# A change to a kernel

A Trainium2 kernel in Tile. Each change is traced through the code before it is run; then its result is given, and at the end why.

## The inputs

From the reference program:

~~~python
D_MODEL = 1024
BATCH = 1
SEQ = 2048
DEPTH = 1
GRID_W = 64
HEAD_DIM = 64
NA_HEADS = D_MODEL // 256
NA_WIDTH = NA_HEADS * HEAD_DIM
NA_KR_MAX = 8
NA_KC = 16
MLA_HEADS = D_MODEL // 128
MLA_NOPE = 64
MLA_ROPE = 32
MLA_V = 64
MLA_Q_RANK = 384
MLA_KV_RANK = 256
MLA_WIDTH = MLA_HEADS * MLA_V
ROPE_THETA = 10000.0
Q_BLOCK = 128
CONV_WIDTH = D_MODEL // 4
CONV_K = 3
D_MIX = NA_WIDTH + MLA_WIDTH + CONV_WIDTH
D_IN = 3 * NA_WIDTH + MLA_Q_RANK + MLA_KV_RANK + MLA_ROPE + 3 * CONV_WIDTH
OUT_GROUPS = D_MIX // HEAD_DIM
D_FF = -(-8 * D_MODEL // (3 * 256)) * 256
EPS = 1e-6
kernel_name = 'hybrid_na_mla_shortconv_encoder'
_drawn_inputs = setup_inputs
def setup_inputs(seed: int = 0) -> dict:
    key = jax.random.key(seed)
    ks = jax.random.split(key, 24)
    f32 = jnp.float32
    def dense(k, shape, fan_in, mult=1.0):
        return jax.random.normal(k, shape, f32) * (mult * fan_in ** -0.5)
    def gain(k, shape):
        return 1.0 + 0.05 * jax.random.normal(k, shape, f32)
    def small(k, shape, s):
        return s * jax.random.normal(k, shape, f32)
    L = DEPTH
    return {
        'x': jax.random.normal(ks[0], (BATCH, SEQ, D_MODEL), f32),
        'c': jax.random.normal(ks[1], (BATCH, D_MODEL), f32),
        'positions': jnp.broadcast_to(jnp.arange(SEQ, dtype=jnp.int32), (BATCH, SEQ)),
        'norm1_g': gain(ks[2], (L, D_MODEL)),
        'norm2_g': gain(ks[3], (L, D_MODEL)),
        'w_ada': dense(ks[4], (L, D_MODEL, 6 * D_MODEL), D_MODEL, 0.5),
        'b_ada': small(ks[5], (L, 6 * D_MODEL), 0.02),
        'w_in': dense(ks[6], (L, D_MODEL, D_IN), D_MODEL),
        'na_q_g': gain(ks[7], (L, HEAD_DIM)),
        'na_k_g': gain(ks[8], (L, HEAD_DIM)),
        'na_rpb': small(ks[9], (L, NA_HEADS, 2 * NA_KR_MAX - 1, 2 * NA_KC - 1), 0.05),
        'mla_q_a_g': gain(ks[10], (L, MLA_Q_RANK)),
        'mla_kv_a_g': gain(ks[11], (L, MLA_KV_RANK)),
        'mla_w_uq': dense(ks[12], (L, MLA_Q_RANK, MLA_HEADS * (MLA_NOPE + MLA_ROPE)), MLA_Q_RANK),
        'mla_w_ukv': dense(ks[13], (L, MLA_KV_RANK, MLA_HEADS * (MLA_NOPE + MLA_V)), MLA_KV_RANK),
        'mla_qn_g': gain(ks[14], (L, MLA_NOPE)),
        'mla_kn_g': gain(ks[15], (L, MLA_NOPE)),
        'mla_qr_g': gain(ks[16], (L, MLA_ROPE)),
        'mla_kr_g': gain(ks[17], (L, MLA_ROPE)),
        'conv_w': dense(ks[18], (L, CONV_K, CONV_WIDTH), CONV_K),
        'conv_b': small(ks[19], (L, CONV_WIDTH), 0.02),
        'out_norm_g': gain(ks[20], (L, D_MIX)),
        'w_out': dense(ks[21], (L, D_MIX, D_MODEL), D_MIX),
        'w_gu': dense(ks[22], (L, D_MODEL, 2 * D_FF), D_MODEL),
        'w_down': dense(ks[23], (L, D_FF, D_MODEL), D_FF),
    }
def setup_inputs(seed=0):
    import zlib
    import numpy as np
    out = dict(_drawn_inputs(seed))
    spreads = {}
    factors = {'norm1_g': 3.715,
     'norm2_g': 4.034,
     'na_q_g': 8.0,
     'na_k_g': 8.0,
     'na_rpb': 8.0,
     'mla_q_a_g': 8.0,
     'mla_kv_a_g': 5.076,
     'mla_qn_g': 8.0,
     'mla_kn_g': 8.0,
     'mla_qr_g': 8.0,
     'mla_kr_g': 8.0,
     'conv_b': 64.0,
     'out_norm_g': 4.079}
    for name, (base, spread) in spreads.items():
        noise = np.random.default_rng([zlib.crc32(name.encode()), seed]).standard_normal(out[name].shape)
        drawn = base * np.exp(spread * noise) if base else spread * noise
        out[name] = __import__('jax').numpy.asarray(drawn.astype(out[name].dtype))
    for name, factor in factors.items():
        out[name] = (out[name] * factor).astype(out[name].dtype)
    return out
~~~

## The kernel

This version passes the check below. Parts that the changes do not touch are left out, as marked.

~~~python
# ... lines 1 to 5 stand in the diff
from concourse import mybir
from concourse.masks import make_identity
from concourse._compat import with_exitstack
F32 = mybir.dt.float32
F32R = mybir.dt.float32r
BF16 = mybir.dt.bfloat16
I32 = mybir.dt.int32
# ... lines 13 to 15 left out
ET = mybir.EngineType
PSUM = bass.MemoryType.PSUM
DRAM = bass.MemoryType.DRAM
P = 128
T = 2048
D = 1024
KD = D // P
CH = 512
NCH = T // CH
NTT = CH // P
HD = 64
NAH = 4
MH = 8
NOPE = 64
ROPE = 32
QKD = NOPE + ROPE
QR = 384
KVR = 256
# ... lines 34 to 41 left out
C_N1 = 56
C_N2 = 64
# ... lines 44 to 53 left out
RWIN = [(0, 11), (4, 15), (12, 15), (20, 12)]
CWIN = [(0, 24), (8, 32), (24, 32), (40, 24)]
# ... lines 56 to 66 left out
def encoder_trunk(ctx: ExitStack, tc: tile.TileContext, x, cols, pos, inv, rg, ind, sel, b_ada, w_ada, w_adat, crow, w_in,
                  nbias, w_uq, w_ukv, w_out, w_gu, w_down, out, dbg=None):
    nc = tc.nc
    v, s, g, pe = nc.vector, nc.scalar, nc.gpsimd, nc.tensor
    dma = nc.sync.dma_start
    const = ctx.enter_context(tc.tile_pool(name="const", bufs=1))
# ... lines 73 to 79 left out
    qrh, qrl = scratch([MH * ROPE, T], "qrh"), scratch([MH * ROPE, T], "qrl")
    knh, knl = scratch([MH * NOPE, T], "knh"), scratch([MH * NOPE, T], "knl")
    krh, krl = scratch([ROPE + 1, T], "krh"), scratch([ROPE, T], "krl")
# ... lines 83 to 91 left out
    ones_f = const.tile([P, P], F32, name="ones_f")
# ... lines 93 to 97 left out
    a1 = const.tile([P, KD], F32, name="a1")
    b1 = const.tile([P, KD], F32, name="b1")
    a2 = const.tile([P, KD], F32, name="a2")
    b2 = const.tile([P, KD], F32, name="b2")
    g1b = const.tile([P, D], F32, name="g1b")
    g2b = const.tile([P, D], F32, name="g2b")
    gnq = const.tile([P, 1], F32, name="gnq")
    v.tensor_scalar(gnq, colt[:, C_NQ:C_NQ + 1], HD ** -0.5, None, ALU.mult)
    cact = const.tile([P, KD], F32, name="cact")
    s.activation(cact, colt[:, C_C:C_C + KD], AF.Silu)
    def rstd(dst, ssq, n, inv_n):
        g.tensor_scalar(dst, ssq, inv_n, EPS, ALU.mult, ALU.add)
        g.tensor_tensor(out=dst, in0=dst, in1=mh[:, 0:1].broadcast_to([P, n]), op=ALU.pow)
# ... lines 111 to 128 stand in the diff
        def bank_tp():
            return banks["tp"].tile([P, CH], F32, name="tp")
        def rstd_n(dst, ssq, n, inv_n):
            t = small.tile([P, 32], F32, name="nt")
            u = small.tile([P, 32], F32, name="nu")
            v.tensor_scalar(t[:, :n], ssq, inv_n, EPS, ALU.mult, ALU.add)
            s.activation(u[:, :n], t[:, :n], AF.Sqrt)
            v.reciprocal(u[:, :n], u[:, :n])
            w = small.tile([P, 32], F32, name="nw")
            v.tensor_tensor(out=w[:, :n], in0=u[:, :n], in1=u[:, :n], op=ALU.mult)
# ... lines 139 to 145 stand in the diff
                for k in range(2):
                    ck = cact[:, k0 + k:k0 + k + 1]
                    if k0 + k == 0:
                        v.tensor_scalar(acc, wt[:, k], ck, None, ALU.mult)
                    else:
                        v.scalar_tensor_tensor(acc, wt[:, k], ck, acc, ALU.mult, ALU.add)
            return acc
        def ada_load(i, f):
            wts = []
            for e in range(2):
                wt = ada.tile([P, D], F32, name="wt")
                r0 = (2 * i + e) * D + f * P
                dma(wt, w_adat[r0:r0 + P])
                wts.append(wt)
            return wts
        def ada_cols(i, f, wts, a_, b_, gcol):
            su = small.tile([P, 2], F32, name="su")
            for e, wt in enumerate(wts):
                v.scalar_tensor_tensor(wt, wt, 1.0, cb, ALU.mult, ALU.mult, accum_out=su[:, e:e + 1])
            b0 = C_BADA + 3 * i * KD + f
            v.tensor_tensor(out=b_[:, f:f + 1], in0=su[:, 0:1], in1=colt[:, b0:b0 + 1], op=ALU.add)
            v.scalar_tensor_tensor(a_[:, f:f + 1], su[:, 1:2], 1.0, colt[:, b0 + KD:b0 + KD + 1], ALU.add, ALU.add)
            v.tensor_tensor(out=a_[:, f:f + 1], in0=a_[:, f:f + 1], in1=colt[:, gcol + f:gcol + f + 1], op=ALU.mult)
        def ada_rows(dst, c0, j):
# ... lines 170 to 178 stand in the diff
        kta = tabs.tile([P, NT, ROPE], F32, name="kta")
        ktb = tabs.tile([P, NT, ROPE], F32, name="ktb")
        def rope_tables():
# ... lines 182 to 192 stand in the diff
            ang = tm.tile([P, NT, 16], F32, name="ang", tag="qn")
            v.tensor_tensor(out=ang, in0=posf[:, :, None].broadcast_to([P, NT, 16]),
                            in1=invt[:, None, :].broadcast_to([P, NT, 16]), op=ALU.mult)
            rn = tm.tile([P, NT, 16], F32, name="rn", tag="qrp")
            v.tensor_scalar(rn, ang, 1.0 / (2.0 * math.pi), MAGIC, ALU.mult, ALU.add)
            v.tensor_scalar(rn, rn, MAGIC, None, ALU.subtract)
            c_1 = 6.28125
            rest = 2.0 * math.pi - c_1
# ... lines 201 to 218 left out
        def split_w(raw, kk, n, eng=v):
            hi = wh.tile([P, 2, CH], F32R, name="whi")
            lo = wh.tile([P, 2, CH], F32R, name="wlo")
            s.activation(hi[:, :kk, :n], raw[:, :kk, :n], AF.Copy)
            eng.tensor_tensor(out=lo[:, :kk, :n], in0=raw[:, :kk, :n], in1=hi[:, :kk, :n].bitcast(F32),
                              op=ALU.subtract)
            return hi, lo
        def load_raw(parts):
            raw = wr.tile([P, 2, CH], F32, name="raw")
# ... lines 228 to 252 stand in the diff
            for t in range(NTT):
                pe.transpose(out=tp[:w, t * P:(t + 1) * P], in_=src(t), identity=ident)
            return tp
        def split_scaled(tp, hi, lo, gcol, w=P):
            s.activation(hi, tp, AF.Copy, scale=gcol)
            v.scalar_tensor_tensor(lo, tp, gcol, hi.bitcast(F32), ALU.mult, ALU.subtract)
        def cols_of(w, c0, n):
            return lambda k0, kk: [(0, n, w[k0 * P:(k0 + kk) * P, c0:c0 + n])]
        def load_x(c):
            xt = []
            for t in range(NTT):
                xx = xp.tile([P, D], F32, name="xx")
                dma(xx, x[c * CH + t * P:c * CH + (t + 1) * P, :])
                xt.append(xx)
            return xt
        def stats_x(xt):
            ssx = small.tile([P, NTT], F32, name="ssx")
            for t in range(NTT):
                junk = junkp.tile([P, D], BF16, name="junk")
                s.activation(junk, xt[t], AF.Square, accum_out=ssx[:, t:t + 1])
            rx = small.tile([P, NTT], F32, name="rx")
            rstd_n(rx, ssx, NTT, 1.0 / D)
            return rx
        def scale_x(xt, rx, c0=0, c1=D):
            for t in range(NTT):
                v.tensor_scalar(xt[t][:, c0:c1], xt[t][:, c0:c1], rx[:, t:t + 1], None, ALU.mult)
        def flip_x(xt, f):
            return transposes(lambda t: xt[t][:, f * P:(f + 1) * P], P)
        def modulate(tp, hT, f, eng):
            th = hp.tile([P, CH], F32R, name="hh")
            tl = hp.tile([P, CH], F32R, name="hl")
            s.activation(th, tp, AF.Identity, scale=a1[:, f:f + 1], bias=b1[:, f:f + 1])
            hf = junkp.tile([P, CH], F32, name="hf", bufs=2)
# ... lines 286 to 295 stand in the diff
            for t in range(NTT):
                junk = junkp.tile([P, D], BF16, name="junk")
                v.tensor_copy(cq[:, t], ps[t][:, :QR])
                s.activation(junk[:, :QR], cq[:, t], AF.Square, accum_out=ss[:, t:t + 1])
            rs = small.tile([P, NTT], F32, name="rsq")
            rstd_n(rs, ss, NTT, 1.0 / QR)
            for t in range(NTT):
                v.tensor_scalar(cq[:, t], cq[:, t], rs[:, t:t + 1], None, ALU.mult)
# ... lines 304 to 319 stand in the diff
                junk = junkp.tile([P, D], BF16, name="junk")
                v.tensor_copy(ckv[:, t], ps[t][:, :NKV])
                s.activation(junk[:, :KVR], ckv[:, t, :KVR], AF.Square, accum_out=ss[:, t:t + 1])
                s.activation(junk[:, KVR:NKV], ckv[:, t, KVR:], AF.Square,
                             accum_out=ss[:, NTT + t:NTT + t + 1])
            rs = small.tile([P, 2 * NTT], F32, name="rsk")
            rstd_n(rs[:, :NTT], ss[:, :NTT], NTT, 1.0 / KVR)
            rstd_n(rs[:, NTT:], ss[:, NTT:], NTT, 1.0 / ROPE)
            for t in range(NTT):
                v.tensor_scalar(ckv[:, t, :KVR], ckv[:, t, :KVR], rs[:, t:t + 1], None, ALU.mult)
                v.tensor_scalar(ckv[:, t, KVR:], ckv[:, t, KVR:], rs[:, NTT + t:NTT + t + 1], None, ALU.mult)
            kr = tm.tile([P, NTT, ROPE], F32, name="kr")
            kr2 = tm.tile([P, NTT, ROPE], F32, name="kr2")
            tsl = slice(c * NTT, (c + 1) * NTT)
            krn = ckv[:, :, KVR:]
            v.tensor_tensor(out=kr, in0=krn, in1=kta[:, tsl], op=ALU.mult)
            v.tensor_tensor(out=kr2[:, :, 0:16], in0=krn[:, :, 16:32], in1=ktb[:, tsl, 0:16], op=ALU.mult)
            v.tensor_tensor(out=kr2[:, :, 16:32], in0=krn[:, :, 0:16], in1=ktb[:, tsl, 16:32], op=ALU.mult)
            v.tensor_tensor(out=kr, in0=kr, in1=kr2, op=ALU.add)
            return ckv, kr
        def t_ckv(c, a):
# ... lines 341 to 359 stand in the diff
            ss = small.tile([P, NTT, 8], F32, name="ssn")
            for t in range(NTT):
                s.activation(qk[:, t], ps[t], AF.Copy)
                sq = junkp.tile([P, CH], F32, name="sq", bufs=2)
                s.activation(sq, qk[:, t], AF.Square)
                v.reduce_sum(ss[:, t], sq.rearrange("p (h d) -> p h d", d=HD), axis=AX.X)
            rs = small.tile([P, NTT, 8], F32, name="rsn")
            rstd_n(rs.rearrange("p a b -> p (a b)"), ss.rearrange("p a b -> p (a b)"), NTT * 8, 1.0 / HD)
            for t in range(NTT):
                qv = qk[:, t].rearrange("p (h d) -> p h d", d=HD)
                (v if t < 2 else g).tensor_tensor(out=qv, in0=qv, in1=rs[:, t, :, None].broadcast_to([P, 8, HD]),
# ... lines 371 to 380 stand in the diff
                if j < 2:
                    tv = tp.rearrange("p (r a b) -> p a r b", a=4, b=16)
                    ehv = eh.rearrange("p (a r b) -> p a r b", a=4, b=16)
                    s.activation(ehv, tv, AF.Copy, scale=gnq)
                    tg = junkp.tile([P, CH], F32, name="hf", bufs=2)
                    v.tensor_scalar(tg.rearrange("p (a r b) -> p a r b", a=4, b=16), tv, gnq, None, ALU.mult)
                    g.tensor_tensor(out=el, in0=tg, in1=eh.bitcast(F32), op=ALU.subtract)
                else:
                    split_scaled(tp, eh, el, colt[:, C_NK:C_NK + 1])
# ... lines 390 to 399 stand in the diff
            for i, (c0, w) in enumerate(CWIN):
                dma(nvg[i][c * 8:(c + 1) * 8],
                    nvt[csl, :].rearrange("(r q) d -> r q d", q=GW)[:, c0:c0 + w, :])
        carry = {}
        def w_conv(j, k0):
            return [(i * P, P, w_in[k0 * P:(k0 + 2) * P, 1440 + i * 256 + j * P:1440 + i * 256 + (j + 1) * P])
                    for i in range(3)]
        def feat_major(ps, hT, k, hi, lo):
            first, last = k == 0, k == KD - 1
            th, tl = hT[k]
# ... lines 410 to 423 stand in the diff
            ut = cv.tile([P, CH + 4], F32, name="ut")
            gb = cv.tile([P, CH + 2], F32, name="gb")
            cu = cv.tile([P, 4], F32, name=f"cu{j}")
            if c == 0:
# ... lines 428 to 444 left out
            y = cv.tile([P, CH + 2], F32, name="y")
            cw = lambda i: colt[:, C_CW + 2 * i + j:C_CW + 2 * i + j + 1]
            g.tensor_scalar(y[:, :n], ut[:, 0:n], cw(0), colt[:, C_CB + j:C_CB + j + 1], ALU.mult, ALU.add)
            v.scalar_tensor_tensor(y[:, :n], ut[:, 1:n + 1], cw(1), y[:, :n], ALU.mult, ALU.add)
            v.scalar_tensor_tensor(y[:, :n], ut[:, 2:n + 2], cw(2), y[:, :n], ALU.mult, ALU.add)
            g.tensor_tensor(out=y[:, :n], in0=y[:, :n], in1=gb[:, :n], op=ALU.mult)
# ... lines 451 to 457 stand in the diff
            for t in range(NTT):
                pv = ps[t][:, :QR].rearrange("p (h d) -> p h d", d=QKD)
                s.activation(qn[:, t], pv[:, :, :NOPE], AF.Copy)
                v.tensor_copy(qrp[:, t], pv[:, :, NOPE:])
                sq = junkp.tile([P, CH], F32, name="sq", bufs=2)
                sqn = sq[:, :4 * NOPE].rearrange("p (h d) -> p h d", d=NOPE)
                sqr = sq[:, 4 * NOPE:4 * QKD].rearrange("p (h d) -> p h d", d=ROPE)
# ... lines 465 to 471 left out
            qrr = tm.tile([P, NTT, 4, ROPE], F32, name="qrr")
# ... lines 473 to 478 left out
            tsl = slice(c * NTT, (c + 1) * NTT)
            bc = lambda ap: ap[:, :, None, :].broadcast_to([P, NTT, 4, ap.shape[-1]])
            v.tensor_tensor(out=qrr, in0=qrp, in1=bc(qta[:, tsl]), op=ALU.mult)
            g.tensor_tensor(out=qr2[:, :, :, 0:16], in0=qrp[:, :, :, 16:32], in1=bc(qtb[:, tsl, 0:16]), op=ALU.mult)
            v.tensor_tensor(out=qr2[:, :, :, 16:32], in0=qrp[:, :, :, 0:16], in1=bc(qtb[:, tsl, 16:32]), op=ALU.mult)
            v.tensor_tensor(out=qrr, in0=qrr, in1=qr2, op=ALU.add)
            return qn, qrr
# ... lines 486 to 492 stand in the diff
                split_scaled(tp, eh, el, colt[:, C_QN:C_QN + 1])
# ... lines 494 to 517 stand in the diff
                split_scaled(tp, eh, el, colt[:, C_KN:C_KN + 1])
# ... lines 519 to 531 stand in the diff
                banks[name] = c0.enter_context(tc.tile_pool(name=name + "0", bufs=n, reuse_waits="tile", space=PSUM))
            with tc.manual_schedule(engines={ET.PE, ET.Activation, ET.DVE, ET.Pool, ET.SP}):
                dma(cb, crow.broadcast_to([P, D]))
# ... lines 535 to 621 stand in the diff
    with ExitStack() as c3:
        mk3 = lambda name, bufs, **kw: c3.enter_context(tc.tile_pool(name=name, bufs=bufs, reuse_waits="tile", **kw))
        mxp = mk3("mxp", 3, side="right")
        hds = [mk3("hda", 1, side="right")]
# ... lines 626 to 645 left out
        def max_step(h, qc, j, mx):
            qh, _, kh = heads[h][:3]
            t, i = j // 2, j % 2
            qs = qh[:QKD, qc * CH + t * P:qc * CH + (t + 1) * P]
            ps = pmx.tile([P, 2, CH], F32, name="ps")
# ... lines 651 to 658 left out
        with ExitStack() as c2:
            mk = lambda name, bufs, **kw: c2.enter_context(tc.tile_pool(name=name, bufs=bufs, reuse_waits="tile", **kw))
# ... lines 661 to 673 left out
            def load_keys(c):
                csl = slice(c * CH, (c + 1) * CH)
# ... lines 676 to 680 left out
            def load_rows(r):
                for h in range(NAH):
                    a = nqp.tile([P, CH], F32R, name=f"nq{h}")
                    hs, rc = slice(h * HD, (h + 1) * HD), slice(r * CH, (r + 1) * CH)
# ... lines 685 to 687 left out
            def load_unit(r, cg):
                r0, nr = RWIN[r]
                c0, wc = CWIN[cg]
# ... lines 691 to 705 left out
            def scores(r, cg, h):
                r0, nr = RWIN[r]
                c0, wc = CWIN[cg]
# ... lines 709 to 725 left out
            def kts(r, cg):
                nr, wc = RWIN[r][1], CWIN[cg][1]
                return [(i * wc, min(4, nr - i) * wc) for i in range(0, nr, 4)]
            def flip(r, cg, h, pr):
                kt = kts(r, cg)
                tp = pst.tile([P, CH], F32, name="tp")
                for j, (o, n) in enumerate(kt):
                    pe.transpose(out=tp[:n, j * P:(j + 1) * P], in_=pr[:, o:o + n], identity=ident)
                pt = nw.tile([P, 4, P], F32, name="pt")
                n0 = kt[0][1]
                nf = sum(1 for _, n in kt if n == n0)
                s.activation(pt[:n0, :nf], tp[:n0, :nf * P].rearrange("p (j q) -> p j q", q=P), AF.Copy)
                if nf < len(kt):
                    n = kt[-1][1]
                    s.activation(pt[:n, nf], tp[:n, nf * P:(nf + 1) * P], AF.Copy)
                return pt
# ... lines 742 to 780 left out
        mk = mk3
# ... lines 782 to 784 left out
        small = mk4("small3", 4)
# ... lines 786 to 808 left out
        def dw_load(w, gb, row0, n, half, k0):
            hs = slice(half * CH, (half + 1) * CH)
            kk = min(2, n - k0)
# ... lines 812 to 816 left out
        def mix_in(c, pool, bank, res, adders, per, bper):
            csl = slice(c * CH, (c + 1) * CH)
            mh_ = pool.tile([P, KD, CH], F32R, name="th")
            ml_ = pool.tile([P, KD, CH], F32R, name="tl")
# ... lines 821 to 823 left out
            lat = xnp.tile([P, NTT, CH], F32, name="xn")
# ... lines 825 to 833 left out
            raws, sqs = {}, []
            order = (0, 1, 6, 7, 2, 3, 4, 5)
            def stats():
                f, sqh, sql = sqs.pop(0)
                fs = slice(f * 16, (f + 1) * 16)
# ... lines 839 to 914 left out
        def sums(u, tl, stage):
            h, qc = u
            acc = tl["acc"]
# ... lines 918 to 939 left out
        def score(u, kp):
            h, qc = u
            qh, ql, kh, kl, _ = heads[h]
# ... lines 943 to 954 left out
        def add_sums(kp, tl):
            acc, p = tl["acc"], tl["p"]
# ... lines 957 to 966 left out
        with tc.manual_schedule(engines={ET.PE, ET.Activation, ET.DVE, ET.Pool}):
            for n in range(0, nslots + 6, 2):
# ... lines 969 to 976 left out
                        state[u] = dict(p={}, op=None, acc=acp.tile([P, 2, CH], F32, name="acc"))
# ... lines 978 to 1014 left out
                if ui == len(mla) - 3 and kp == NP - 2:
                    mT = []
                    spare = pmx.tile([P, 2, CH], F32, name="ps")
                    nbank = iter(range(2 * KD))
                    side = mix_in(0, tTa, lambda: spare[:, next(nbank) % 2], mT, (v, g), 2, 1)
# ... lines 1020 to 1026 left out
    mk = mk4
# ... lines 1028 to 1036 left out
    def dw_prep(raw, kk):
        hi = wsp.tile([P, 2, CH], F32R, name="whi")
        lo = wsp.tile([P, 2, CH], F32R, name="wlo")
# ... lines 1040 to 1046 left out
    def gate_prep(raw):
        hi = wsp.tile([P, KD, P], F32R, name="whi")
        lo = wsp.tile([P, KD, P], F32R, name="wlo")
# ... lines 1050 to 1054 left out
    stream, loaded, split = [], list(pre), []
# ... lines 1056 to 1064 left out
        for f0, n in groups:
# ... lines 1066 to 1071 left out
    taken = [0]
    def weights_next():
        i = taken[0]
        taken[0] += 1
        while len(loaded) < min(i + 3, len(stream)):
            ld, _, args = stream[len(loaded)]
            loaded.append(ld(*args))
        while len(split) < min(i + 2, len(stream)):
            j = len(split)
            split.append(stream[j][1](*loaded[j]))
        return split[i]
    def step(side, n=1):
        for _ in range(n):
            next(side, None)
    def accumulate(lhs, x1, side, n_side=1, done=None):
        n = len(lhs)
        blocks = [(half, k0) for half in range(2) for k0 in range(0, n, 2)]
        for i, (half, k0) in enumerate(blocks):
# ... lines 1090 to 1092 left out
            hi, lo = weights_next()
            if callable(x1) and i:
                x1 = x1()
            for k in range(k0, min(k0 + 2, n)):
                th, tl = lhs[k]
                first, last = k == 0, k == n - 1
                for t in range(NTT):
                    sl = slice(t * P, (t + 1) * P)
# ... lines 1101 to 1117 left out
    def norm2(x1, res):
# ... lines 1119 to 1126 left out
        hh = tTa.tile([P, KD, CH], F32R, name="th")
        hl = tTa.tile([P, KD, CH], F32R, name="tl")
        xns = []
        for hf in range(2):
            xn = xnp.tile([P, NTT, CH], F32, name="xn")
# ... lines 1132 to 1149 left out
    def gate_up(h2, side):
        for u in range(2):
            hi, lo = weights_next()
            ps = bank()
            for k in range(KD):
                th, tl = h2[k]
# ... lines 1156 to 1170 left out
    with tc.manual_schedule(engines={ET.PE, ET.SP}):
# ... lines 1172 to 1185 left out
        for c in range(NCH):
            x1 = x1s[c]
            side = none
            for f0, n in groups:
# ... lines 1190 to 1193 left out
                if f0 == GS and 2 <= c + 2 - (c > 0) < NCH:
                    side = mix(c + 2 - (c > 0))
# ... lines 1196 to 1214 left out
def _bias_tables(rpb):
    rows = T // GW
    outs = []
    for rc in range(3):
        rgi = (0, 1, 3)[rc]
        for cc in range(3):
            cgi = (0, 1, 3)[cc]
            r0, nr = RWIN[rgi]
            c0, wc = CWIN[cgi]
# ... lines 1224 to 1270 left out
def kernel(**inputs):
# ... lines 1272 to 1275 left out
    for name, a in _layout(inputs).items():
        a = np.ascontiguousarray(a)
        arrays[f"in_{name}"] = a
        args.append(nc.dram_tensor(f"in_{name}", a.shape, mybir.dt.from_np(a.dtype), kind="ExternalInput").ap())
# ... lines 1280 to 1284 left out
~~~

## The check

Each version is built for the chip and then run in the instruction-level simulator with its race detector on. The run must end, and the outputs must be finite and agree with the reference within bounds. A version can fail by a data race, a semaphore race, a deadlock, NaN or inf, wrong values, a read of memory that it has not written, or a refusal by the build. The simulator fills memory that was never written with NaN and refuses most reads of bytes that still belong to an earlier tile. Tile gives a tile its slot at its first write; tiles of one tag take their slots in the order in which the code first writes them, while other ready work may be reordered; a deadlock over slots is found when the kernel is built. The race detector takes semaphore waits and drains, with what follows from them, as order. Queue order serves between TensorE's matmuls and transposes, except in the row-tile case below; on another engine it does not order a compute instruction's write after an earlier compute instruction's read, whatever the distance. It also counts as data races, when nothing orders them, two engines on one PSUM bank and 32-partition quadrant, reads included; two matmuls from different row tiles of one tiling mode into one bank and quadrant; and two Pool instructions in which different Q7 cores both read or both write the same 16 partitions, the cores being counted from each operand's start partition. A wait on an engine's compute instruction covers its earlier compute instructions. Most reads of SBUF or PSUM bytes last written under another tensor's name are refused, padding included.

## Change 1, to the kernel above

~~~diff
--- before.py
+++ after.py
@@ -1,5 +1,7 @@
 import math
+from collections import deque
 from contextlib import ExitStack
+from functools import partial
 import numpy as np
 import concourse.bass as bass
 import concourse.tile as tile
@@ -111,18 +113,19 @@
     with ExitStack() as c1:
         mk = lambda name, bufs, **kw: c1.enter_context(tc.tile_pool(name=name, bufs=bufs, reuse_waits="tile", **kw))
         xp = mk("xp", 4)
-        hp = mk("hp", 9)
-        ada = mk("ada", 5)
+        ada = mk("ada", 4)
         adacc = mk("adacc", 1)
+        tabs = mk("tabs", 1)
+        latq = mk("latq", 3)
+        tm = mk("tm", 1)
+        small = mk("small", 4)
+        hp = mk("hp", 8)
         junkp = mk("junk", 1)
-        small = mk("small", 4)
         wr = mk("wr", 3)
         wh = mk("wh", 2)
-        lat = mk("lat", 3)
-        tm = mk("tm", 1)
+        lat = mk("lat", 2)
         ev = mk("ev", 2)
         cv = mk("cv", 1)
-        tabs = mk("tabs", 1)
         banks = {}
         def bank_mm():
             return banks["mm"].tile([P, CH], F32, name="mm")
@@ -139,7 +142,7 @@
             v.scalar_tensor_tensor(w[:, :n], w[:, :n], -0.5, t[:, :n], ALU.mult, ALU.mult)
             v.scalar_tensor_tensor(dst, w[:, :n], 1.5, u[:, :n], ALU.add, ALU.mult)
         def ada_acc(c0):
-            acc = adacc.tile([P, CH], F32, name="acc")
+            acc = adacc.tile([P, CH], F32, name="acc", bufs=2)
             for k0 in range(0, KD, 2):
                 wt = ada.tile([P, 2, CH], F32, name="wt")
                 dma(wt, w_ada[k0 * P:(k0 + 2) * P, c0:c0 + CH].rearrange("(k p) n -> p k n", p=P))
@@ -170,9 +173,11 @@
             js = slice(j * CH, (j + 1) * CH)
             dma(dst[:, js], b_ada[:, c0 + j * CH:c0 + (j + 1) * CH].broadcast_to([P, CH]))
             acc = ada_acc(c0 + j * CH)
-            ps = bank_tp()
-            pe.matmul(ps, ones_f, acc, start=True, stop=True)
-            v.tensor_tensor(out=dst[:, js], in0=dst[:, js], in1=ps, op=ALU.add)
+            def put():
+                ps = bank_tp()
+                pe.matmul(ps, ones_f, acc, start=True, stop=True)
+                v.tensor_tensor(out=dst[:, js], in0=dst[:, js], in1=ps, op=ALU.add)
+            return put
         NT = T // P
         qta = tabs.tile([P, NT, ROPE], F32, name="qta")
         qtb = tabs.tile([P, NT, ROPE], F32, name="qtb")
@@ -182,11 +187,11 @@
             neg = tm.tile([1, T], F32, name="neg", tag="qk")
             g.memset(neg, -1.0)
             dma(krh[ROPE:ROPE + 1, :], neg)
-            posi = tm.tile([P, NT], I32, name="posi", tag="cq")
+            posi = small.tile([P, NT], I32, name="posi", bufs=1)
             dma(posi, pos)
-            posf = tm.tile([P, NT], F32, name="posf", tag="ckv")
+            posf = small.tile([P, NT], F32, name="posf", bufs=1)
             v.tensor_copy(posf, posi)
-            invt = tm.tile([P, 16], F32, name="invt", tag="kr")
+            invt = small.tile([P, 16], F32, name="invt", bufs=1)
             dma(invt, inv.broadcast_to([P, 16]))
             rgt = tm.tile([P, 2 * ROPE], F32, name="rgt", tag="qrr")
             dma(rgt, rg.broadcast_to([P, 2 * ROPE]))
@@ -228,25 +233,49 @@
             for off, w, ap in parts:
                 dma(raw[:, :ap.shape[0] // P, off:off + w], ap.rearrange("(k p) n -> p k n", p=P))
             return raw
-        def load_w(parts, kk, n):
-            return split_w(load_raw(parts), kk, n)
+        stream, loaded, split, taken = [], [], [], [0]
+        def load_upto(n):
+            while len(loaded) < min(n, len(stream)):
+                loaded.append(load_raw(stream[len(loaded)][0]))
+        def split_upto(n, eng=v):
+            while len(split) < min(n, len(stream)):
+                _, kk, w = stream[len(split)]
+                split.append(split_w(loaded[len(split)], kk, w, eng))
+        def weights_next():
+            i = taken[0]
+            taken[0] += 1
+            load_upto(i + 3)
+            split_upto(i + 2)
+            return split[i]
+        side = deque()
+        def tick():
+            if side:
+                side.popleft()()
+        def later(n):
+            side.extend([lambda: None] * n)
         def tok_major(ps, hT, nk, n, k, hi, lo):
             first, last = k == 0, k == nk - 1
             th, tl = hT[k]
+            def low(t):
+                pe.matmul(ps[t][:, :n], tl[:, t * P:(t + 1) * P], hi, start=False, stop=last)
             for t in range(NTT):
                 sl = slice(t * P, (t + 1) * P)
                 pe.matmul(ps[t][:, :n], th[:, sl], hi, start=first, stop=False)
                 pe.matmul(ps[t][:, :n], th[:, sl], lo, start=False, stop=False)
-                pe.matmul(ps[t][:, :n], tl[:, sl], hi, start=False, stop=last)
-        def proj(hT, nk, n, parts, before=None):
+                if last:
+                    low(t)
+            if not last:
+                for t in range(NTT):
+                    low(t)
+        def proj(hT, nk, n, before=None):
             ps = [bank_mm() for _ in range(NTT)]
             for k0 in range(0, nk, 2):
-                if before:
-                    before(k0)
-                kk = min(2, nk - k0)
-                hi, lo = load_w(parts(k0, kk), kk, n)
-                for k in range(kk):
+                hi, lo = weights_next()
+                for k in range(min(2, nk - k0)):
+                    if before:
+                        before(k0 + k)
                     tok_major(ps, hT, nk, n, k0 + k, hi[:, k, :n], lo[:, k, :n])
+                    tick()
             return ps
         def transposes(src, w):
             tp = bank_tp()
@@ -286,10 +315,6 @@
             v.tensor_scalar(hf, tp, a1[:, f:f + 1], b1[:, f:f + 1], ALU.mult, ALU.add)
             eng.tensor_tensor(out=tl, in0=hf, in1=th.bitcast(F32), op=ALU.subtract)
             hT.append((th, tl))
-        def make_h(xt, hT, fs):
-            for f in fs:
-                modulate(flip_x(xt, f), hT, f, g if f % 2 else v)
-        w_cq = cols_of(w_in, 768, QR)
         def p_cq(c, ps):
             cq = tm.tile([P, NTT, QR], F32, name="cq")
             ss = small.tile([P, NTT], F32, name="ssq")
@@ -304,16 +329,17 @@
             return cq
         def t_cq(c, cq):
             cqT = []
-            for k in range(QR // P):
+            def flip(k):
                 tp = transposes(lambda t: cq[:, t, k * P:(k + 1) * P], P)
-                th = lat.tile([P, CH], F32R, name="cqh")
-                tl = lat.tile([P, CH], F32R, name="cql")
+                th = latq.tile([P, CH], F32R, name="cqh")
+                tl = latq.tile([P, CH], F32R, name="cql")
                 split_scaled(tp, th, tl, colt[:, C_QA + k:C_QA + k + 1])
                 cqT.append((th, tl))
+            side.extend(partial(flip, k) for k in range(QR // P))
             return cqT
         NKV = KVR + ROPE
         def p_ckv(c, hT):
-            ps = proj(hT, KD, NKV, cols_of(w_in, 1152, NKV))
+            ps = proj(hT, KD, NKV)
             ckv = tm.tile([P, NTT, NKV], F32, name="ckv")
             ss = small.tile([P, 2 * NTT], F32, name="ssk")
             for t in range(NTT):
@@ -341,19 +367,21 @@
             ckv, kr = a
             csl = slice(c * CH, (c + 1) * CH)
             ckvT = []
-            for k in range(KVR // P):
+            def flip(k):
                 tp = transposes(lambda t: ckv[:, t, k * P:(k + 1) * P], P)
-                th = lat.tile([P, CH], F32R, name="ckh", bufs=2)
-                tl = lat.tile([P, CH], F32R, name="ckl", bufs=2)
+                th = lat.tile([P, CH], F32R, name="ckh")
+                tl = lat.tile([P, CH], F32R, name="ckl")
                 split_scaled(tp, th, tl, colt[:, C_KVA + k:C_KVA + k + 1])
                 ckvT.append((th, tl))
-            tp = transposes(lambda t: kr[:, t], ROPE)
-            eh = ev.tile([P, CH], F32R, name="eh")
-            el = ev.tile([P, CH], F32R, name="el")
-            s.activation(eh[:ROPE], tp[:ROPE], AF.Copy)
-            v.tensor_tensor(out=el[:ROPE], in0=tp[:ROPE], in1=eh[:ROPE].bitcast(F32), op=ALU.subtract)
-            dma(krh[:ROPE, csl], eh[:ROPE].bitcast(F32))
-            dma(krl[:, csl], el[:ROPE].bitcast(F32))
+            def flip_r():
+                tp = transposes(lambda t: kr[:, t], ROPE)
+                eh = ev.tile([P, CH], F32R, name="eh")
+                el = ev.tile([P, CH], F32R, name="el")
+                s.activation(eh[:ROPE], tp[:ROPE], AF.Copy)
+                v.tensor_tensor(out=el[:ROPE], in0=tp[:ROPE], in1=eh[:ROPE].bitcast(F32), op=ALU.subtract)
+                dma(krh[:ROPE, csl], eh[:ROPE].bitcast(F32))
+                dma(krl[:, csl], el[:ROPE].bitcast(F32))
+            side.extend([partial(flip, 0), partial(flip, 1), flip_r])
             return ckvT
         def heads_norm(ps):
             qk = tm.tile([P, NTT, CH], F32, name="qk")
@@ -371,10 +399,10 @@
                                                   op=ALU.mult)
             return qk
         def p_nqk(c, hT):
-            return heads_norm(proj(hT, KD, CH, cols_of(w_in, 0, CH)))
+            return heads_norm(proj(hT, KD, CH))
         def t_nqk(c, qk):
             csl = slice(c * CH, (c + 1) * CH)
-            for j in range(4):
+            def flip(j):
                 tp = transposes(lambda t: qk[:, t, j * P:(j + 1) * P], P)
                 eh = ev.tile([P, CH], F32R, name="eh")
                 el = ev.tile([P, CH], F32R, name="el")
@@ -390,10 +418,11 @@
                 psl = slice((j % 2) * P, (j % 2 + 1) * P)
                 dma((nqh if j < 2 else nkhd)[psl, csl], eh.bitcast(F32))
                 dma((nql if j < 2 else nkld)[psl, csl], el.bitcast(F32))
+            side.extend(partial(flip, j) for j in range(4))
         def p_nv(c, hT):
             csl = slice(c * CH, (c + 1) * CH)
-            ps = proj(hT, KD, KVR, cols_of(w_in, 512, KVR))
-            nv = tm.tile([P, NTT, KVR], F32, name="nv", tag="ckv")
+            ps = proj(hT, KD, KVR)
+            nv = cv.tile([P, NTT, KVR], F32, name="nv")
             for t in range(NTT):
                 s.activation(nv[:, t], ps[t][:, :KVR], AF.Copy)
             dma(nvt[csl, :].rearrange("(t p) d -> p t d", p=P), nv)
@@ -410,14 +439,15 @@
             for i in range(3):
                 sl = slice(i * P, (i + 1) * P)
                 pe.matmul(ps[i], hi[:, sl], th, start=first, stop=False)
-                pe.matmul(ps[i], hi[:, sl], tl, start=False, stop=False)
-                pe.matmul(ps[i], lo[:, sl], th, start=False, stop=last)
+                pe.matmul(ps[i], lo[:, sl], th, start=False, stop=False)
+                pe.matmul(ps[i], hi[:, sl], tl, start=False, stop=last)
         def p_conv(c, hT, j):
             ps = [bank_mm() for _ in range(3)]
             for k0 in range(0, KD, 2):
-                hi, lo = load_w(w_conv(j, k0), 2, 3 * P)
+                hi, lo = weights_next()
                 for k in range(2):
                     feat_major(ps, hT, k0 + k, hi[:, k], lo[:, k])
+                    tick()
             conv(c, j, ps)
         def conv(c, j, ps):
             tok0 = c * CH
@@ -451,7 +481,7 @@
             o0 = 1 if c == 0 else 0
             dma(mixT[768 + j * P:768 + (j + 1) * P, tok0 - 1 + o0:tok0 - 1 + n], y[:, o0:n])
         def p_uq(c, cqT, grp):
-            ps = proj(cqT, QR // P, QR, cols_of(w_uq, grp * QR, QR))
+            ps = proj(cqT, QR // P, QR)
             ss = small.tile([P, 2, NTT * 4], F32, name="ssu")
             qn = tm.tile([P, NTT, 4, NOPE], F32, name="qn")
             qrp = tm.tile([P, NTT, 4, ROPE], F32, name="qrp")
@@ -486,7 +516,7 @@
         def t_uq(c, a, grp):
             qn, qrr = a
             csl = slice(c * CH, (c + 1) * CH)
-            for j in range(2):
+            def flip(j):
                 tp = transposes(lambda t: qn[:, t, 2 * j:2 * j + 2].rearrange("p h d -> p (h d)"), P)
                 eh = ev.tile([P, CH], F32R, name="eh")
                 el = ev.tile([P, CH], F32R, name="el")
@@ -494,24 +524,26 @@
                 psl = slice((grp * 2 + j) * P, (grp * 2 + j + 1) * P)
                 dma(qnh[psl, csl], eh.bitcast(F32))
                 dma(qnl[psl, csl], el.bitcast(F32))
-            tp = transposes(lambda t: qrr[:, t].rearrange("p h d -> p (h d)"), P)
-            eh = ev.tile([P, CH], F32R, name="eh")
-            el = ev.tile([P, CH], F32R, name="el")
-            s.activation(eh, tp, AF.Copy)
-            v.tensor_tensor(out=el, in0=tp, in1=eh.bitcast(F32), op=ALU.subtract)
-            psl = slice(grp * P, (grp + 1) * P)
-            dma(qrh[psl, csl], eh.bitcast(F32))
-            dma(qrl[psl, csl], el.bitcast(F32))
+            def flip_r():
+                tp = transposes(lambda t: qrr[:, t].rearrange("p h d -> p (h d)"), P)
+                eh = ev.tile([P, CH], F32R, name="eh")
+                el = ev.tile([P, CH], F32R, name="el")
+                s.activation(eh, tp, AF.Copy)
+                v.tensor_tensor(out=el, in0=tp, in1=eh.bitcast(F32), op=ALU.subtract)
+                psl = slice(grp * P, (grp + 1) * P)
+                dma(qrh[psl, csl], eh.bitcast(F32))
+                dma(qrl[psl, csl], el.bitcast(F32))
+            side.extend([partial(flip, 0), partial(flip, 1), flip_r])
         def ukv(off):
             wv = w_ukv.rearrange("a (h d) -> a h d", d=P)
             def parts(k0, kk):
                 return [(h * HD, HD, wv[k0 * P:(k0 + kk) * P, h, off:off + HD]) for h in range(MH)]
             return parts
         def p_kn(c, ckvT):
-            return heads_norm(proj(ckvT, 2, CH, ukv(0)))
+            return heads_norm(proj(ckvT, 2, CH))
         def t_kn(c, kn):
             csl = slice(c * CH, (c + 1) * CH)
-            for j in range(4):
+            def flip(j):
                 tp = transposes(lambda t: kn[:, t, j * P:(j + 1) * P], P)
                 eh = ev.tile([P, CH], F32R, name="eh")
                 el = ev.tile([P, CH], F32R, name="el")
@@ -519,13 +551,33 @@
                 psl = slice(j * P, (j + 1) * P)
                 dma(knh[psl, csl], eh.bitcast(F32))
                 dma(knl[psl, csl], el.bitcast(F32))
+            side.extend(partial(flip, j) for j in range(4))
         def p_v(c, ckvT):
-            ps = proj(ckvT, 2, CH, ukv(HD))
+            ps = proj(ckvT, 2, CH)
             for t in range(NTT):
                 vt = ev.tile([P, MH, HD], F32, name="vt")
                 s.activation(vt, ps[t].rearrange("p (h d) -> p h d", d=HD), AF.Copy)
                 dma(vd[:, :, c * NTT + t, :], vt)
-        cb = junkp.tile([P, D], F32, name="cb")
+        def queue_w(parts, nk, n):
+            for k0 in range(0, nk, 2):
+                kk = min(2, nk - k0)
+                stream.append((parts(k0, kk), kk, n))
+        w_cq = cols_of(w_in, 768, QR)
+        for k0 in range(0, KD, 2):
+            stream += [(w_cq(k0, 2), 2, QR), (w_conv(0, k0), 2, 3 * P)]
+        for c in range(NCH):
+            if c:
+                queue_w(w_cq, KD, QR)
+            queue_w(cols_of(w_in, 1152, NKV), KD, NKV)
+            queue_w(cols_of(w_in, 0, CH), KD, CH)
+            queue_w(cols_of(w_uq, 0, QR), QR // P, QR)
+            queue_w(cols_of(w_in, 512, KVR), KD, KVR)
+            queue_w(ukv(0), 2, CH)
+            queue_w(cols_of(w_uq, QR, QR), QR // P, QR)
+            for j in range(1 if c == 0 else 0, 2):
+                queue_w(lambda k0, kk, j=j: w_conv(j, k0), KD, 3 * P)
+            queue_w(ukv(HD), 2, CH)
+        cb = adacc.tile([P, D], F32, name="cb")
         hT = []
         with ExitStack() as c0:
             for name, n in (("mm", 7), ("tp", 1)):
@@ -535,87 +587,102 @@
                 xt = load_x(0)
                 s.activation(cb, cb, AF.Silu)
                 wts = {0: ada_load(0, 0)}
-                raws = {}
-                def fetch(k0):
-                    raws[k0] = load_raw(w_cq(k0, 2)), load_raw(w_conv(0, k0))
-                fetch(0)
+                load_upto(2)
                 wts[1] = ada_load(0, 1)
                 rx = stats_x(xt)
                 scale_x(xt, rx, 0, 2 * P)
                 ps_q = [bank_mm() for _ in range(NTT)]
                 ps_c = [bank_mm() for _ in range(3)]
-                wq = wc = None
                 tp = flip_x(xt, 0)
                 for f in range(KD):
                     k = f % 2
+                    load_upto(f + 3)
+                    ada_cols(0, f, wts.pop(f), a1, b1, C_N1)
                     if f + 2 < KD:
                         wts[f + 2] = ada_load(0, f + 2)
-                        if k:
-                            fetch(f + 1)
-                    ada_cols(0, f, wts.pop(f), a1, b1, C_N1)
+                    if k == 0:
+                        split_upto(f + 1)
                     modulate(tp, hT, f, g)
                     if k == 0:
-                        rq, rc = raws.pop(f)
-                        wq = split_w(rq, 2, QR)
-                        wc = split_w(rc, 2, 3 * P, g)
+                        split_upto(f + 2, g)
                     if f == 0:
                         scale_x(xt, rx, 2 * P)
+                    wq, wc = split[f - k], split[f - k + 1]
                     tok_major(ps_q, hT, KD, QR, f, wq[0][:, k, :QR], wq[1][:, k, :QR])
                     if f + 1 < KD:
                         tp = flip_x(xt, f + 1)
                     feat_major(ps_c, hT, f, wc[0][:, k], wc[1][:, k])
+                load_upto(KD + 2)
+                split_upto(KD + 1)
                 cq = p_cq(0, ps_q)
                 conv(0, 0, ps_c)
+                taken[0] = KD
         banks.update(mm=mk("pmm", 6, space=PSUM), tp=mk("ptp", 2, space=PSUM))
-        rest = [lambda f0=f0: [ada_cols(1, f, ada_load(1, f), a2, b2, C_N2) for f in (f0, f0 + 1)]
-                for f0 in range(0, KD, 2)]
-        rest += [lambda j=j: ada_rows(g1b, 2 * D, j) for j in range(2)]
-        rest += [lambda j=j: ada_rows(g2b, 5 * D, j) for j in range(2)]
+        def cols2(f0):
+            for f in (f0, f0 + 1):
+                ada_cols(1, f, ada_load(1, f), a2, b2, C_N2)
+            return lambda: None
+        rest = deque([partial(cols2, f0) for f0 in range(0, KD, 2)]
+                     + [partial(ada_rows, d, c0, j) for d, c0 in ((g1b, 2 * D), (g2b, 5 * D)) for j in range(2)])
+        def flip_h(xt, hT, ahead):
+            if len(hT) < min(KD, ahead):
+                f = len(hT)
+                modulate(flip_x(xt, f), hT, f, g if f % 2 else v)
         def vectors():
             if rest:
-                rest.pop(0)()
-        for c in range(NCH):
-            lastc = c == NCH - 1
-            if c:
-                hT = []
-                cq = p_cq(c, proj(hT, KD, QR, w_cq, lambda k0: make_h(xt, hT, range(k0, k0 + 2))))
-            else:
-                rope_tables()
-            kv = p_ckv(c, hT)
-            cqT = t_cq(c, cq)
-            qk = p_nqk(c, hT)
-            ckvT = t_ckv(c, kv)
-            if not lastc:
+                puts.append(rest.popleft()())
+        def drain():
+            while side:
+                tick()
+        puts = []
+        with tc.manual_schedule(engines={ET.PE, ET.SP}):
+            for c in range(NCH):
+                lastc = c == NCH - 1
+                if c:
+                    xt, hT = xn, hn
+                    cq = p_cq(c, proj(hT, KD, QR, lambda k: flip_h(xt, hT, k + 3)))
+                else:
+                    rope_tables()
+                drain()
+                vectors()
+                kv = p_ckv(c, hT)
+                if not lastc:
+                    xn, hn = load_x(c + 1), []
+                cqT = t_cq(c, cq)
+                later(1)
+                ckvT = t_ckv(c, kv)
+                side.extend(puts)
+                puts.clear()
+                qk = p_nqk(c, hT)
+                drain()
+                if not lastc:
+                    scale_x(xn, stats_x(xn))
+                vectors()
                 u0 = p_uq(c, cqT, 0)
+                later(3)
+                t_nqk(c, qk)
+                p_nv(c, hT)
+                drain()
+                t_uq(c, u0, 0)
+                side.extend(puts)
+                puts.clear()
+                kn = p_kn(c, ckvT)
                 if c:
                     vectors()
-                t_nqk(c, qk)
-                p_nv(c, hT)
-                t_uq(c, u0, 0)
                 u1 = p_uq(c, cqT, 1)
-                vectors()
-                xt = load_x(c + 1)
-                scale_x(xt, stats_x(xt))
+                drain()
+                later(2)
+                t_kn(c, kn)
+                t_uq(c, u1, 1)
                 if c:
                     p_conv(c, hT, 0)
-                t_uq(c, u1, 1)
-                kn = p_kn(c, ckvT)
-                vectors()
+                side.extend(puts)
+                puts.clear()
+                if not lastc:
+                    later(5 - len(side))
+                    side.extend([partial(flip_h, xn, hn, KD)] * 5)
                 p_conv(c, hT, 1)
-                t_kn(c, kn)
                 p_v(c, ckvT)
-            else:
-                p_nv(c, hT)
-                t_nqk(c, qk)
-                p_conv(c, hT, 0)
-                p_conv(c, hT, 1)
-                u0 = p_uq(c, cqT, 0)
-                kn = p_kn(c, ckvT)
-                t_uq(c, u0, 0)
-                u1 = p_uq(c, cqT, 1)
-                t_kn(c, kn)
-                p_v(c, ckvT)
-                t_uq(c, u1, 1)
     SC = QKD ** -0.5
     c4 = ctx.enter_context(ExitStack())
     mk4 = lambda name, bufs, **kw: c4.enter_context(tc.tile_pool(name=name, bufs=bufs, reuse_waits="tile", **kw))
~~~

### Trace

1. The hunks, in order.
- Imports: `deque`, `partial`.
- Pools: `hp` 9→8, `ada` 5→4, new `latq` (3), `lat` 3→2, creation order changed.
- `ada_acc`: `acc` gets `bufs=2`.
- `ada_rows`: matmul and add deferred into `put`.
- `rope_tables`: `posi`, `posf`, `invt` move from `tm` tags to `small`.
- New `stream`, `load_upto`, `split_upto`, `weights_next`, `side`, `tick`; `tok_major` reorders the `tl` matmuls; `proj` pulls from the stream.
- `make_h` removed; `t_cq`, `t_ckv`, `t_nqk`, `t_uq`, `t_kn` become deferred flips.
- `nv` moves from `tm` tag `ckv` to `cv`.
- `feat_major`: last two matmuls swapped; `p_conv` ticks.
- The stream is queued; `cb` moves to `adacc`.
- Prologue uses the stream; the main loop is rewritten under `manual_schedule` for PE and SP.

2. Does the stream match consumption? Entries 0–7 alternate cq and conv0, and `split[f - k], split[f - k + 1]` takes them; `taken[0] = KD` = 8. Per chunk the queue is cq 4 (c>0), ckv 4, nqk 4, uq0 2, nv 4, kn 1, uq1 2, conv 4 or 8, v 1. The loop calls p_cq, p_ckv, p_nqk, p_uq(0), p_nv, p_kn, p_uq(1), p_conv, p_v. These agree, and `w_conv` is evaluated inside `queue_w` with `j=j` bound.

3. Can `wr` (3) or `wh` (2) form a slot cycle? `weights_next` loads to i+2 and splits to i+1. Raw i+2 takes the slot of raw i−1, split at call i−2. Split i+1 takes the slot of split i−1, whose matmuls precede it. In the prologue at f=0: loads 0–2, splits 0, 1. f=1: load 3 on raw 0's slot. f=2: load 4; split 2 waits for `tok_major(1)`, split 3 for `feat_major(1)`, both earlier. f=3: load 5 over raw 2, already split. f=7: load 9 over raw 6; split 8 follows `tok_major(7)`. Every wait points backwards. `ada` holds at most `wts[f+1]` and `wts[f+2]`, four tiles, since `ada_cols(0, f, wts.pop(f), ...)` now precedes the load.

4. PSUM flags. In `tok_major` the first matmul into each `ps[t]` still has `start=first`, and each `ps[t]` is its own bank. Reordering accumulating matmuls moves only rounding. `feat_major` keeps its three products. Banks are 7+1, then 6+2.

5. Ticks, chunk 0. After `p_ckv`, `side` holds 3 cq flips, 1 idle, 3 ckv flips and 1 put: 8, consumed by the 8 ticks of `p_nqk`, then `drain()`. `cqT` and `ckvT` are full before `p_uq` and `p_kn` index them. Then 3 idle plus 4 nqk flips go in the 8 ticks of `p_nv`. `t_uq(0)` queues 3 flips and a put. `p_kn` ticks twice: both `qn` flips. The 3 ticks of `p_uq(1)` run `flip_r` and the put inside `proj`, before the new `qn`, `qrp`, `qrr` are written. `kn` reuses tag `qk` after the nqk flips have drained. Then `side` = 2+4+3 = 9; `later(5 - 9)` adds none; 5 `flip_h` make 14. `p_conv(0, hT, 1)` ticks 8, `p_v` 2; four `flip_h` remain, `hn` has 1.

6. Does `flip_h` overrun `hp` (8 per tag)? At c=0 the first `flip_h` runs in `p_v`, after every read of the old `hT`. In `p_cq` at c=1, `before(k)` and the ticks give lengths 2,3 | 4,5 | 5,6 | 6,7 | 7 | 8, with `hT[k]` present each time. At c=1 and 2, `p_conv(c, hT, 0)` eats 8 of 9. One flip plus the puts remain, padded to 5, then 5 `flip_h`. These run at ticks after k=5, 6, 7 of `p_conv(c, hT, 1)` and the two of `p_v`. `hn[0..2]` take slots of old `hT[0..2]`, last read at k=0–2. `hn` reaches 5; `before` adds one at each of k=3 to 5, up to 8. No forward wait arises.

7. `xp` (4): `load_x(c + 1)` follows `p_cq`, where all flips of `xt` are done. At c=3, 9 entries meet 16 ticks and `side` ends empty.

8. `rest` has 8 entries. `vectors()` runs twice at c=0 and three times at c=1 and 2: cols2 ×4, g1b j0 (c=1 third), g1b j1, g2b j0, g2b j1 (c=2). Each put is queued before the next-but-one `ada_acc`, so two `acc` slots suffice. `a2`, `b2`, `g1b`, `g2b` are all written. `cb` is written by the DMA and Silu in the prologue, under its own name.

9. `rope_tables` still borrows `qk`, `qrr`, `qn`, `qrp` from `tm`. At c=0 none of these is live; `cq` is live but no longer borrowed. `nv` left tag `ckv`, so deferred ckv flips meet no rival. Lines 201–218 are left out. On SP, `dma(krh[ROPE:ROPE + 1, :], neg)` waits for the memset, and `load_x(c + 1)` for earlier transposes.

10. SBUF, bytes per partition. Changed: `hp` −4096; `ada` −4096; `acc` +2048; `cb` moves, 0; `latq`+`lat` 12288+8192 as before; `posi`/`posf`/`invt` +192; `nv` +4096. Net about −1850, so space is no worse than the passing version, barring alignment from the new pool order.

11. Can deferred ops race? Tile tracks each tile, so the flips' reads of `cq`, `ckv`, `qn`, `kn` are waited on. In `flip`, ScalarE and VectorE both read `tp`; the Trainium skill, PSUM — Partial Sum Buffer, counts two reads of one bank and quadrant as a collision. `split_scaled` orders them through `hi.bitcast(F32)`. In the j<2 branch of `t_nqk` the pair is unchanged, and both reads are of one tile, which Tile serialises per bank. New Pool work is `split_upto(f + 2, g)`, the same subtraction as before, on all 128 partitions from 0, with no PSUM operand.

12. A cycle through fixed PE order? `put` on PE needs `acc`, which needs DVE work and `wt` DMAs earlier in SP order. `ada` `wt` slots free by DVE reads alone. `ev` stores on SP wait on flips earlier in PE order, and weight loads behind them are needed only by later matmuls. `p_v` at 4 banks follows `conv`'s evacuation (lines 428–444 are left out), which is issued earlier. Program order is a valid serial order for every tag counted.

13. Weighing. No fault was followed to a failure. The riskiest new access is `flip_h` writing `hh`/`hl` into slots of the live `hT` during `p_conv(c, hT, 1)`; `later(5 - len(side))` holds it until those entries are read. Second comes the deferred `flip_r` reading `qrr`, closed by its tick falling inside `proj` of `p_uq(c, cqT, 1)`. What remains is slot reordering on the unpinned engines and pool placement. The forecast is a pass.

Verdict before the run: it passes the check (chance of passing: 75 in 100).

### Result

The version passed the check.

## Why change 1 passed

A near version deadlocked:

~~~text
DeadlockException: Deadlock detected!
Tile posi_663 (needed by I-664, InstDMACopy from kernel.py::191) is waiting for a slot of tag 'cq' of pool 'tm' (bufs=1); all of that tag's slots are held by cq_603.
Tile ut_3316 (needed by I-3319, InstTensorCopy from kernel.py::461) is waiting for a slot of tag 'ut' (without tag= or offset=, a tile's tag is its name) of pool 'cv' (bufs=1); all of that tag's slots are held by ut_1840.
Tile gb_3317 (needed by I-3320, InstTensorCopy from kernel.py::462) is waiting for a slot of tag 'gb' (without tag= or offset=, a tile's tag is its name) of pool 'cv' (bufs=1); all of that tag's slots are held by gb_1841.
[cut]
~~~

From that version to this one:

~~~diff
--- before.py
+++ after.py
@@ -188,9 +188,9 @@
             g.memset(neg, -1.0)
             dma(krh[ROPE:ROPE + 1, :], neg)
-            posi = tm.tile([P, NT], I32, name="posi", tag="cq")
+            posi = small.tile([P, NT], I32, name="posi", bufs=1)
             dma(posi, pos)
-            posf = tm.tile([P, NT], F32, name="posf", tag="ckv")
+            posf = small.tile([P, NT], F32, name="posf", bufs=1)
             v.tensor_copy(posf, posi)
-            invt = tm.tile([P, 16], F32, name="invt", tag="kr")
+            invt = small.tile([P, 16], F32, name="invt", bufs=1)
             dma(invt, inv.broadcast_to([P, 16]))
             rgt = tm.tile([P, 2 * ROPE], F32, name="rgt", tag="qrr")
~~~

The weakest place is `rope_tables()` at c=0, now inside `manual_schedule(engines={ET.PE, ET.SP})`. `cq` from the prologue holds the single slot of tag `cq` until the `t_cq` flips have read it, and these are deferred to the ticks of `p_nqk`.

The near version kept `posi = tm.tile(..., tag="cq")`. Its message says posi_663 waits for that slot, held by cq_603. The message is cut, so the rest of the cycle is likely this. The prologue loads stream entries 0–9. Entry 10, needed by `p_ckv` at k=4, is issued on SP after `dma(posi, pos)`. The flips stand behind those matmuls on PE. The `ut` and `gb` waits are likely downstream.

The rule comes from the message and the code: when all slots of a tag are held, a tile gets one only when a holder is released, and pinned queues cannot reorder to release it. The original kernel has the same `tag="cq"` line. There the loop stood outside `manual_schedule`, so weight loads and the `t_cq` transposes could likely pass the waiting DMA.

`posi = small.tile([P, NT], I32, name="posi", bufs=1)` gives the DMA its own slot and removes the wait. Tags `ckv` and `kr` have no holder at that point, so moving `posf` and `invt` is likely not needed (not run). The deadlock arose at build time and gave no program.

On a chip. No chip run of this version is shown, and a pass in the simulator leaves that open.

The trace in hindsight. Step 9 decided the case with "`cq` is live but no longer borrowed", but it did not follow the cycle through SP and PE that this prevents. Step 13 ranked `flip_h` and `flip_r` as riskiest, while the near version failed on tag `cq`. The tick counts, the lengths of `hn` and the net of −1856 bytes recount correctly. Steps 9 and 12 rested partly on left-out lines of `rope_tables` and `conv`. The pass settles, for the build and the simulator, the doubts about slot order on the unpinned engines and about pool placement.

To carry over. When a loop is put under `manual_schedule` and readers are deferred, check each borrowed `tag=` with one slot: find its holder at the new tile's first write, and see whether the holder's last reader needs something queued behind that write on a pinned engine.
